# A change to a kernel

A Trainium2 kernel in Tile. Each change is traced through the code before it is run; then its result is given, and at the end why.

## The inputs

From the reference program:

~~~python
D_MODEL = 1024
BATCH = 1
SEQ = 512
DEPTH = 2
HEAD_DIM = 64
N_HEADS = D_MODEL // HEAD_DIM
BRANCH_WIDTH = N_HEADS * HEAD_DIM
N_MIXERS = 2
DILATED_PAIRS = ((128, 1), (512, 4), (2048, 16))
N_DIL_GROUPS = len(DILATED_PAIRS)
T5_BUCKETS = 32
T5_MAX_DISTANCE = 1024
GRID_W = 64
NA_ROWS = 8
NA_COLS = 16
NA_COL_BLOCK = 16
NA_SLAB = NA_COL_BLOCK + NA_COLS
RMS_EPS = 1e-6
NEG_INF = -1e30
N_A_LAYERS = (DEPTH + N_MIXERS - 1) // N_MIXERS
N_B_LAYERS = DEPTH // N_MIXERS
A_IN_COLS = N_DIL_GROUPS * 3 * BRANCH_WIDTH + BRANCH_WIDTH
B_IN_COLS = 4 * BRANCH_WIDTH
kernel_name = "hybrid_dilated_neighbourhood_encoder"
_drawn_inputs = setup_inputs
def setup_inputs(seed: int = 0) -> dict:
    key = jax.random.key(seed)
    ks = jax.random.split(key, 13)
    f32 = jnp.float32
    x = jax.random.normal(ks[0], (BATCH, SEQ, D_MODEL), f32)
    norm_gain = 1.0 + 0.02 * jax.random.normal(ks[1], (DEPTH, D_MODEL), f32)
    a_w_in = jax.random.normal(ks[2], (N_A_LAYERS, D_MODEL, A_IN_COLS), f32) * D_MODEL ** -0.5
    a_w_out = jax.random.normal(ks[3], (N_A_LAYERS, BRANCH_WIDTH, D_MODEL), f32) * BRANCH_WIDTH ** -0.5
    a_q_gain = 1.0 + 0.02 * jax.random.normal(ks[4], (N_A_LAYERS, N_DIL_GROUPS, HEAD_DIM), f32)
    a_k_gain = 1.0 + 0.02 * jax.random.normal(ks[5], (N_A_LAYERS, N_DIL_GROUPS, HEAD_DIM), f32)
    t5_bias = 0.1 * jax.random.normal(ks[6], (N_DIL_GROUPS * N_HEADS, T5_BUCKETS), f32)
    b_w_in = jax.random.normal(ks[7], (N_B_LAYERS, D_MODEL, B_IN_COLS), f32) * D_MODEL ** -0.5
    b_w_out = jax.random.normal(ks[8], (N_B_LAYERS, BRANCH_WIDTH, D_MODEL), f32) * BRANCH_WIDTH ** -0.5
    b_q_gain = 1.0 + 0.02 * jax.random.normal(ks[9], (N_B_LAYERS, HEAD_DIM), f32)
    b_k_gain = 1.0 + 0.02 * jax.random.normal(ks[10], (N_B_LAYERS, HEAD_DIM), f32)
    b_rpb = 0.1 * jax.random.normal(ks[11], (N_B_LAYERS, N_HEADS, 2 * NA_ROWS - 1, 2 * NA_COLS - 1), f32)
    return {"x": x, "norm_gain": norm_gain, "a_w_in": a_w_in, "a_w_out": a_w_out,
            "a_q_gain": a_q_gain, "a_k_gain": a_k_gain, "t5_bias": t5_bias,
            "b_w_in": b_w_in, "b_w_out": b_w_out, "b_q_gain": b_q_gain,
            "b_k_gain": b_k_gain, "b_rpb": b_rpb}
def setup_inputs(seed=0):
    import zlib
    import numpy as np
    out = dict(_drawn_inputs(seed))
    spreads = {}
    factors = {'norm_gain': 8.0,
     'a_q_gain': 8.0,
     'a_k_gain': 8.0,
     't5_bias': 8.0,
     'b_q_gain': 8.0,
     'b_k_gain': 8.0,
     'b_rpb': 7.248}
    for name, (base, spread) in spreads.items():
        noise = np.random.default_rng([zlib.crc32(name.encode()), seed]).standard_normal(out[name].shape)
        drawn = base * np.exp(spread * noise) if base else spread * noise
        out[name] = __import__('jax').numpy.asarray(drawn.astype(out[name].dtype))
    for name, factor in factors.items():
        out[name] = (out[name] * factor).astype(out[name].dtype)
    return out
~~~

## The kernel

This version passes the check below. Parts that the changes do not touch are left out, as marked.

~~~python
import math
from contextlib import ExitStack
from itertools import chain, cycle
import numpy as np
import concourse.bass as bass
import concourse.tile as tile
from concourse import mybir
from concourse.masks import make_identity
from concourse._compat import with_exitstack
F32 = mybir.dt.float32
F32R = mybir.dt.float32r
I32 = mybir.dt.int32
AF = mybir.ActivationFunctionType
ALU = mybir.AluOpType
AX = mybir.AxisListType
PSUM = bass.MemoryType.PSUM
DRAM = bass.MemoryType.DRAM
P = 128
S = 512
D = 1024
DH = 64
NHC = 8
KT = 8
EPS = 1e-6
SCALE = DH ** -0.5
BIG = 1e30
EXT = S + 64
A_HC = 1280 * KT
A_OUT = A_HC * NHC
B_IN = A_OUT + KT * D
B_HC = 512 * KT
B_OUT = B_IN + B_HC * NHC
W_COLS = B_OUT + KT * D
# ... lines 34 to 46 left out
):
    nc = tc.nc
    ctx.enter_context(tc.manual_schedule(engines={mybir.EngineType.PE}))
    cp = ctx.enter_context(tc.tile_pool(name="cp", bufs=1))
    big = ctx.enter_context(tc.tile_pool(name="big", bufs=1))
    wp = ctx.enter_context(tc.tile_pool(name="wp", bufs=3))
    wk = ctx.enter_context(tc.tile_pool(name="wk", bufs=2))
    ps_acc = ctx.enter_context(tc.tile_pool(name="ps_acc", bufs=4, space=PSUM))
    ps_log = ctx.enter_context(tc.tile_pool(name="ps_log", bufs=2, space=PSUM))
    ps_tp = ctx.enter_context(tc.tile_pool(name="ps_tp", bufs=1, space=PSUM))
    ps_o = ctx.enter_context(tc.tile_pool(name="ps_o", bufs=1, space=PSUM))
    dr = ctx.enter_context(tc.tile_pool(name="dr", bufs=1, space=DRAM))
    def sb(t, off, dims):
        return bass.AP(t.tensor, t.offset + off, [t.ap[0]] + dims)
    mid_rc = lambda t: sb(t, 64, [[128, 3], [1, 8], [8, 16]])
    edge_rc = lambda t: sb(t, 0, [[448, 2], [1, 8], [8, 8]])
    mid_q = lambda t: sb(t, 0, [[128, 3], [16, 8], [1, 16]])
    edge_q = lambda t: sb(t, 384, [[64, 2], [8, 8], [1, 8]])
    mid_o = lambda t: sb(t, 64, [[128, 3], [16, 8], [1, 16]])
    edge_o = lambda t: sb(t, 0, [[448, 2], [8, 8], [1, 8]])
    mid_cr = lambda t: sb(t, 64, [[128, 3], [1, 16], [16, 8]])
    edge_cr = lambda t: sb(t, 0, [[448, 2], [1, 8], [8, 8]])
    mid_n = lambda t: sb(t, 64, [[128, 3], [8, 16], [1, 8]])
    edge_n = lambda t: sb(t, 0, [[448, 2], [8, 8], [1, 8]])
    ident = cp.tile([P, P], F32, name="ident")
    make_identity(nc, ident)
    xm_d = dr.tile([S, D], F32, name="xm_d")
    l0_d = dr.tile([16, 4, 400], F32, name="l0_d")
    l12_d = dr.tile([16, 512], F32, name="l12_d")
    r_d = dr.tile([EXT, 1], F32, name="r_d")
    lb_d = dr.tile([P, 376], F32, name="lb_d")
    gb_d = dr.tile([P, 248], F32, name="gb_d")
    vh = [cp.tile([P, 4, 192], F32R, name=f"vh{i}") for i in range(2)]
    vl = [cp.tile([P, 4, 192], F32R, name=f"vl{i}") for i in range(2)]
    v12 = [cp.tile([P, 2, 4, 192], F32, name=f"v12_{i}") for i in range(2)]
    for i in range(2):
        nc.gpsimd.memset(vh[i].bitcast(F32)[:, :, 64:128], 1.0)
        nc.gpsimd.memset(vl[i].bitcast(F32)[:, :, 64:128], 0.0)
        nc.gpsimd.memset(
            v12[i].rearrange("p a b c -> p (a b) c")[:, :, 64:128], 1.0
        )
    pt_edge = {
        0: cp.tile([P, 512], F32, name="p_first"),
        3: cp.tile([P, 512], F32, name="p_last"),
    }
    nc.gpsimd.memset(pt_edge[0][:, 0:64], 0.0)
    nc.gpsimd.memset(pt_edge[3][:, 448:512], 0.0)
    hn_h = big.tile([P, KT, EXT], F32R, name="hn_h")
    hn_l = big.tile([P, KT, EXT], F32R, name="hn_l")
    x_all = big.tile([P, 4, D], F32, tag="y", name="x_all")
    y_l = big.tile([P, KT, S], F32R, name="y_l")
    def rsqrt(eng, r, ss, n, scale):
        v = wk.tile([P, 24], F32, tag="nv", name="nv", bufs=1)
        a = wk.tile([P, 24], F32, tag="na", name="na")
        eng.tensor_scalar(v[:, :n], ss, scale, EPS, op0=ALU.mult, op1=ALU.add)
        eng.tensor_scalar(
            r.bitcast(I32), v[:, :n].bitcast(I32), -0.5, float(0x5F3759DF), op0=ALU.mult, op1=ALU.add
        )
        for _ in range(3):
# ... lines 106 to 114 left out
    def split(raw, n):
        h = wp.tile([P, 512], F32R, tag="wh", name="wh", bufs=4)[:, :n]
        l = wp.tile([P, 512], F32R, tag="wl", name="wl", bufs=4)[:, :n]
        nc.scalar.copy(h, raw)
        turn[0] += 1
        eng = nc.gpsimd if turn[0] * 2 % 5 < 2 else nc.vector
        eng.tensor_sub(l, raw, h.bitcast(F32))
        return h, l
    def order_a(hc):
        return "qkgc" if hc == 0 else "kcqg" if hc == NHC - 1 else "kcgq"
    def blocks():
        for hc in range(NHC):
            b = hc * A_HC
            block = {"k": (b + 896 * KT, 256), "c": (b + 384 * KT, 512), "g": (b + 1152 * KT, 128), "q": (b, 384)}
            yield from (block[i] for i in order_a(hc))
        yield A_OUT, D
        for hc in range(NHC):
            b = B_IN + hc * B_HC
            yield from ((b, 384), (b + 384 * KT, 128))
        yield B_OUT, D
    def loads():
        for off, n in blocks():
            if n == D:
                for k in (*range(KT - 1), *range(KT)):
                    yield w[:, off + k * D : off + (k + 1) * D], D, n
                for k in range(0, KT, 2):
                    o = w[:, off + k * D : off + (k + 2) * D].rearrange("p (k c) -> p k c", k=2)
                    yield o[:, :, 512:D], D, n
                continue
            per = 1024 // n if n != 384 else 2
            for k0 in range(0, KT, per):
                yield w[:, off + k0 * n : off + (k0 + per) * n], per * n, n
    behind = []
    def raws():
        queue = []
        for src, cols, n in loads():
            raw = wp.tile([P, 1024], F32, tag="wraw", name="wraw", bufs=3)
            dst = raw[:, :cols]
            if len(src.shape) == 3:
                dst = dst.rearrange("p (k c) -> p k c", k=2)
            nc.sync.dma_start(dst, src)
            if behind:
                behind.pop()()
            queue.append((raw, cols, n))
            if len(queue) > 2:
                yield queue.pop(0)
        yield from queue
    def splits():
        queue = []
        for raw, cols, n in raws():
            step = 512 if n != 384 else 384
            for c in range(0, cols, step):
                queue.append((*split(raw[:, c : c + step], step), min(n, step)))
                if len(queue) > 3:
                    yield queue.pop(0)
        yield from queue
    def steps():
        for h, l, n in splits():
            for c in range(0, h.shape[1], n):
                yield h[:, c : c + n], l[:, c : c + n]
    clock = [0.0]
    stamp = {(key, -1): 0 for key in ("k0", "k12", "q", "qk")}
    stamp |= {(key, -i, "y"): 0 for key in ("ya", "yb") for i in (1, 2)}
    def matmul(o, l, r, **kw):
        cols = max(r.free_size() / 2.4, l.free_size() / 1.2)
        clock[0] += cols if r.dtype == F32R else r.free_size() * 4 / 2.4 * l.free_size() / P
        nc.tensor.matmul(o, l, r, **kw)
    def transpose(o, i):
        clock[0] += 109
        nc.tensor.transpose(o, i, ident)
    def mm3(o, lh, ll, rh, rl, first, last):
        matmul(o, lh, rh, start=first, stop=False)
        matmul(o, lh, rl, start=False, stop=False)
        matmul(o, ll, rh, start=False, stop=last)
    def project(stat_h, stat_l, n, evac, guard, need=None, order=range(4)):
        acc = {i: ps_acc.tile([P, 512], F32, tag="acc", name="acc") for i in order}
        for k in range(KT):
            if need:
                yield need, min(k + 1, KT - 1)
            if k == KT - 1:
                yield guard
            h, l = next(wsteps)
            for i in order:
                mm3(acc[i][:, :n], stat_h(k, i), stat_l(k, i), h, l, k == 0, k == KT - 1)
                if k == KT - 1:
                    evac(i, acc[i])
                yield
    def project_gate(c0, acc):
        acc.append(ps_acc.tile([P, 512], F32, tag="acc", name="acc"))
        for k in range(KT):
            h, l = next(wsteps)
            mm3(acc[0], h, l, hn_h[:, k, c0 : c0 + S], hn_l[:, k, c0 : c0 + S], k == 0, k == KT - 1)
            yield
    def squares(raw, ss, i, ns):
        sq = wk.tile([P, 384], F32, tag="sq", name="sq")[:, : ns * 64]
        nc.gpsimd.tensor_mul(sq, raw[:, i, :], raw[:, i, :])
        nc.vector.tensor_reduce(
            ss[:, i * ns : (i + 1) * ns], sq.rearrange("p (a b) -> p a b", b=64), axis=AX.X, op=ALU.add
        )
    later = []
    def head_norm(raw, ss, ns, key):
        rs = wk.tile([P, 24], F32, tag="rs", name="rs")
        rsqrt(nc.vector if ns == 6 else nc.gpsimd, rs[:, : 4 * ns], ss[:, : 4 * ns], 4 * ns, 1.0 / DH)
        def scale():
            for i in range(4):
                v = raw[:, i, :].rearrange("p (a b) -> p a b", b=64)
                m = nc.vector.tensor_mul(
                    v, v, rs[:, i * ns : (i + 1) * ns].unsqueeze(2).to_broadcast([P, ns, 64])
                )
                if key == "raw":
                    tc.keep_in_program_order(m)
        if key == "raw":
            later.append(scale)
        else:
            scale()
    def transpose4(raw, c):
        tp = ps_tp.tile([P, 512], F32, tag="tp", name="tp")
        for i in range(4):
            transpose(tp[:, i * P : (i + 1) * P], raw[:, i, c : c + P])
        return tp
    def perm(t):
        return t.rearrange("p (t r j) -> p t j r", t=4, j=4)
    def tjr(t):
        return t.rearrange("p (t j r) -> p t j r", t=4, j=4)
    ng = cp.tile([P, 2, KT], F32, name="ng")
    rs_n = cp.tile([P, 4], F32, name="rs_n")
    rs_k0 = cp.tile([P, 4], F32, name="rs_k0")
    rs_k = cp.tile([P, 4], F32, name="rs_k")
    rs_all = y_l[:, KT - 1, :].bitcast(F32)
    def sum_squares(xt, ssq, t, hf, eng):
        junk = wk.tile([P, 512], F32, tag="p", name="junk")
        c = slice(512 * hf, 512 * hf + 512)
        col = ssq[:, 4 * hf + t : 4 * hf + t + 1]
        if eng == 0:
            i = nc.scalar.activation(junk, xt[:, c], AF.Square, accum_out=col)
            tc.keep_in_program_order(i)
            return
        i = nc.vector.tensor_tensor_reduce(
            out=junk, in0=xt[:, c], in1=xt[:, c], scale=1.0, scalar=0.0, op0=ALU.mult, op1=ALU.add, accum_out=col
        )
        tc.keep_in_program_order(i)
    def row_scale(ssq):
        nc.vector.tensor_add(ssq[:, :4], ssq[:, :4], ssq[:, 4:8])
        rsqrt(nc.vector, rs_n, ssq[:, :4], 4, 1.0 / D)
    def turn_x(xts, layer, k, dst):
        pool, tag = ((ps_tp, "tp"), (ps_log, "log"), (ps_log, "log"))[k % 3]
        n = len(xts)
        tp = pool.tile([P, 512], F32, tag=tag, name="tpn")[:, : n * P]
        for i, xt in enumerate(xts):
            transpose(tp[:, i * P : (i + 1) * P], xt[:, k * P : (k + 1) * P])
        g = ng[:, layer, k : k + 1]
        src, dh, dl = dst(tp, hn_h, hn_l)
        nc.scalar.activation(dh, src, AF.Copy, scale=g)
        nc.vector.scalar_tensor_tensor(dl, src, g, dh.bitcast(F32), op0=ALU.mult, op1=ALU.subtract)
    x_in = [x_all[:, t, :] for t in range(4)]
    def load_x(c0, c1):
        src = bass.AP(x.tensor, x.offset + c0, [[D, P], [P * D, 4], [1, c1 - c0]])
        nc.sync.dma_start(x_all[:, :, c0:c1], src)
    warm = cp.tile([P, 1], F32, name="warm")
# ... lines 274 to 282 left out
    wsteps = steps()
    wsteps = chain([next(wsteps)], wsteps)
    hg = cp.tile([P, 8], F32, name="hg")
    nc.sync.dma_start(hg, head_gain)
    gk = cp.tile([P, 4], F32, name="gk")
    for i, (a, b) in enumerate(((0, 3), (1, 4), (2, 5), (6, 7))):
        nc.vector.scalar_tensor_tensor(
            gk[:, i : i + 1], hg[:, a : a + 1], -SCALE, hg[:, b : b + 1], op0=ALU.mult, op1=ALU.mult
        )
    ssq_a = wk.tile([P, 24], F32, tag="ss", name="ssq")
    def scales_a():
        row_scale(ssq_a)
        nc.sync.dma_start(bass.AP(r_d.tensor, r_d.offset + 64, [[1, P], [P, 4]]), rs_n)
        nc.sync.dma_start(r_d[0:64, :], rs_n[64:P, 3:4])
        line = lambda o, *dims: bass.AP(r_d.tensor, r_d.offset + o, [list(d) for d in dims])
        nc.sync.dma_start(rs_k0, line(0, (1, P), (P, 4)))
        nc.sync.dma_start(rs_k, line(64, (4, P), (1, 4)))
        nc.sync.dma_start(rs_all, line(64, (0, P), (1, S)))
    def norm_a(k):
        turn_x(x_in, 0, k, lambda tp, h, l: (tp, h[:, k, 64:EXT], l[:, k, 64:EXT]))
        for h in (hn_h, hn_l):
            nc.gpsimd.tensor_copy(h[:, k, 0:64], h[:, k, EXT - 64 : EXT].bitcast(F32))
    def bias_lines():
        oh = wk.tile([32, 896], F32, tag="rawq", name="oh", bufs=1)
        nc.sync.dma_start(oh, onehot)
        t5 = wk.tile([32, 48], F32, tag="sq", name="t5")
        nc.sync.dma_start(t5, t5t)
        mk = wk.tile([16, 896], F32, tag="q12", name="mk", bufs=1)
        nc.sync.dma_start(mk, maskc)
        for g, (o, n) in enumerate(((0, 384), (384, 256), (640, 256))):
            pl = ps_log.tile([P, 512], F32, tag="log", name="pl")
# ... lines 314 to 318 left out
        rp = wk.tile([P, 248], F32, tag="sq", name="rp")
        nc.sync.dma_start(rp, rpb)
        nc.gpsimd.tensor_scalar(rp, rp, -1.0, None, op0=ALU.mult)
        lb = wk.tile([P, 376], F32, tag="sq", name="lb")
# ... lines 323 to 327 left out
    def project_qk(stat, n, ns, key, bufkey, hc, rs, more, guard, **kw):
        box = []
        def evac(i, acc):
            if not box:
                box.append(wk.tile([P, 4, ns * 64], F32, tag=bufkey, name=key, bufs=1))
                box.append(wk.tile([P, 24], F32, tag="ss", name="ss"))
            raw, ss = box
            nc.scalar.activation(raw[:, i, :], acc[:, : ns * 64], AF.Copy, scale=rs[:, i : i + 1])
            more(i, acc)
            squares(raw, ss, i, ns)
# ... lines 338 to 342 left out
    def gate_a(hc):
        acc = []
        yield from project_gate(64, acc)
        yield "ya", hc - 2, "y"
        gt = wk.tile([P, S], F32, tag="gt", name="gt")
        eg = wk.tile([P, S], F32, tag="eg", name="eg")
        nc.vector.tensor_mul(tjr(gt), perm(acc[0]), perm(rs_all))
        nc.scalar.activation(eg, gt, AF.Exp, scale=-1.0)
        st["gate", hc] = gt, eg
    def main_a(hc):
        def v12_out(i, acc):
            nc.vector.tensor_scalar(
                sb(v12[hc % 2], i * 192, [[768, 2], [128, 2], [1, 64]]),
                acc[:, 256:512].rearrange("p (g h c) -> p g h c", g=2, h=2),
                rs_k[:, i : i + 1], None, op0=ALU.mult,
            )
# ... lines 359 to 378 left out
    def q_a(hc):
        yield "wait", ("rawq", hc), 9250
        raw = st.pop(("rawq", hc))
        q0h = wk.tile([P, 512], F32R, tag="q0h", name="q0h", bufs=1)
        q0l = wk.tile([P, 512], F32R, tag="q0l", name="q0l", bufs=1)
        q12 = wk.tile([P, 2, 512], F32, tag="q12", name="q12", bufs=1)
        for g in range(3):
            tp = transpose4(raw, g * P)
            if g == 0:
              nc.scalar.copy(tjr(q0h), perm(tp))
              nc.vector.tensor_sub(tjr(q0l), perm(tp), tjr(q0h.bitcast(F32)))
            else:
              nc.vector.tensor_copy(tjr(q12[:, g - 1, :]), perm(tp))
            yield
        st["q", hc] = q0h, q0l, q12
        stamp["q", hc] = 0
    def k_a(hc):
        yield "wait", ("rawk0", hc), 7500
        k0h = wk.tile([P, EXT], F32R, tag="k0h", name="k0h", bufs=1)
        k0l = wk.tile([P, EXT], F32R, tag="k0l", name="k0l", bufs=1)
        tp = transpose4(st.pop(("rawk0", hc)), 0)
        put_k([
            (k0h[:, d : d + n], k0l[:, d : d + n], tp[:, s : s + n]) for d, s, n in ((512, 0, 64), (64, 64, 448))], 0)
        stamp["k0", hc] = 0
        yield 2750
        yield "wait", ("rawk", hc), 10000
        k12 = wk.tile([P, 2, 512], F32, tag="k12", name="k12", bufs=1)
        raw = st.pop(("rawk", hc))
        for g in range(2):
            tp = transpose4(raw, g * P)
            nc.vector.tensor_scalar(k12[:, g, :], tp, gk[:, g + 1 : g + 2], None, op0=ALU.mult)
            yield
        st["k", hc] = k0h, k0l, k12
        stamp["k12", hc] = 0
    def put_v(hc, i, src, rs):
        s = src.rearrange("p (h c) -> p h c", h=2)
        dh = sb(vh[hc % 2], i * 192, [[128, 2], [1, 64]])
        dl = sb(vl[hc % 2], i * 192, [[128, 2], [1, 64]])
        r = rs[:, i : i + 1]
        nc.scalar.activation(dh, s, AF.Copy, scale=r)
        nc.vector.scalar_tensor_tensor(dl, s, r, dh.bitcast(F32), op0=ALU.mult, op1=ALU.subtract)
    def put_k(parts, g):
        for dh, _, src in parts:
            nc.scalar.activation(dh, src, AF.Copy, scale=gk[:, g : g + 1])
        for dh, dl, src in parts:
            nc.vector.scalar_tensor_tensor(
                dl, src, gk[:, g : g + 1], dh.bitcast(F32), op0=ALU.mult, op1=ALU.subtract
            )
    def accumulate(mms, per):
        for i, (d, l, r) in enumerate(mms):
            matmul(d, l, r, start=(i == 0), stop=(i == len(mms) - 1))
            if i % per == per - 1 and i + 1 < len(mms):
                yield
    def gate_head(hd, o, gt, eg):
        a, b = (slice(0, 64), slice(64, 128)) if hd == 0 else (slice(64, 128), slice(0, 64))
        nc.vector.scalar_tensor_tensor(eg[a], eg[a], 1.0, o[b], op0=ALU.add, op1=ALU.mult)
        nc.vector.tensor_mul(gt[a], gt[a], o[a])
    def gate_out(hc, gt, eg, permuted, last):
        yield "tail"
        if permuted:
            pairs = ((lambda t: t.rearrange("p (t j r) -> p t r j", t=4, j=4),
                      lambda t: t.rearrange("p (t r j) -> p t r j", t=4, j=4)),)
        else:
            pairs = ((mid_cr, mid_n), (edge_cr, edge_n))
        for c in range(0, S, P):
            q = slice(c, c + P)
            r = nc.vector.reciprocal(eg[:, q], eg[:, q])
            tc.keep_in_program_order(r)
            if last and permuted:
                nc.vector.tensor_mul(gt[:, q], gt[:, q], eg[:, q])
                src = gt[:, q].rearrange("p (j r) -> p r j", j=4)
                h = st["y_h"][:, hc, q].rearrange("p (r j) -> p r j", j=4)
                l = y_l[:, hc, q].rearrange("p (r j) -> p r j", j=4)
                nc.scalar.copy(h, src)
                nc.vector.tensor_sub(l, src, h.bitcast(F32))
            yield
        if last and permuted:
            return
        eng = nc.vector if last else nc.gpsimd
        eng.tensor_mul(gt, gt, eg)
        for src, dst in pairs:
            h, l = dst(st["y_h"][:, hc, :]), dst(y_l[:, hc, :])
            nc.scalar.copy(h, src(gt))
            eng.tensor_sub(l, src(gt), h.bitcast(F32))
        stamp["ya" if permuted else "yb", hc, "y"] = 0
        yield
    def bias_a(hc):
        e0 = wk.tile([P, 2, 256], F32, tag="e0", name="e0")
        e12 = wk.tile([P, 4, 224], F32, tag="e12", name="e12")
        for hd in range(2):
# ... lines 469 to 473 left out
            for g in range(2):
# ... lines 475 to 477 left out
                )
        return e0, e12
    def bias_b(hc):
        e = wk.tile([P, 2, 384], F32, tag="e12", name="eb")
        for hd in range(2):
# ... lines 483 to 486 left out
            )
            for i, st in enumerate((120, 56)):
                nc.sync.dma_start(
                    e[64 * i : 64 * i + 64, hd, 256:384],
                    bass.AP(gb_d.tensor, gb_d.offset + r0 * 248 + st, [[248, 8], [-8, 8], [1, P]]),
                )
        return e
    def attn_a(hc, tail):
        e0, e12 = st.pop(("e", hc))
        q0h, q0l, q12 = st.pop(("q", hc))
        k0h, k0l, k12 = st.pop(("k", hc))
        gt, eg = st.pop(("gate", hc))
        pts = {}
        def scores(hd, t):
            hs = slice(64 * hd, 64 * hd + 64)
            if t == 0:
                pts[hd] = (
                    wk.tile([P, 1024], F32R, tag="pth", name="pth"),
                    wk.tile([P, 1024], F32R, tag="ptl", name="ptl"),
                    wk.tile([P, 2, 512], F32, tag="pt12", name="pt12"),
                )
            cs, n = (64, 192) if t == 0 else (0, 192) if t == 3 else (0, 256)
            g0 = 256 if t == 3 else cs
            g1 = 0 if t == 3 else 256
            lg = ps_log.tile([P, 512], F32, tag="log", name="log")
            ks = P * t + cs
            qs = slice(P * t, P * t + P)
            mm3(lg[:, g0 : g0 + n], q0h[hs, qs], q0l[hs, qs], k0h[hs, ks : ks + n], k0l[hs, ks : ks + n], True, False)
            for g in range(2):
                for j in range(4):
                    c = P * t + 32 * j
                    matmul(
                        lg[32 * j : 32 * j + 32, g1 + P * g : g1 + P * g + P],
                        q12[hs, g, c : c + 32],
                        k12[hs, g, P * j : P * j + P],
                        start=False,
                        stop=(g == 1),
                    )
            pr = pt_edge[t] if t in pt_edge else wk.tile([P, 512], F32, tag="p", name="p")
            mn = wk.tile([P, 2], F32, tag="mn", name="mn")
            nc.vector.tensor_tensor_reduce(
                out=pr[:, g0 : g0 + n],
                in0=lg[:, g0 : g0 + n],
                in1=e0[:, hd, cs : cs + n],
                scale=1.0,
                scalar=3.0e38,
                op0=ALU.add,
                op1=ALU.min,
                accum_out=mn[:, 0:1],
            )
            v = lambda t_: t_[:, g1 : g1 + 256].rearrange("p (g c) -> p g c", g=2)
            nc.vector.tensor_tensor_reduce(
                out=v(pr),
                in0=v(lg),
                in1=e12[:, 2 * hd : 2 * hd + 2, 96 - 32 * t : 224 - 32 * t],
                scale=1.0,
                scalar=mn[:, 0:1],
                op0=ALU.add,
                op1=ALU.min,
                accum_out=mn[:, 1:2],
            )
            lo, hi = (64, 512) if t == 0 else (0, 448) if t == 3 else (0, 512)
            nc.scalar.activation(pr[:, lo:hi], pr[:, lo:hi], AF.Exp, bias=mn[:, 1:2], scale=-1.0)
            return pr, v
        def turn_p(hd, t, pr, v):
            pth, ptl, pt12 = pts[hd]
            tp = ps_tp.tile([P, 512], F32, tag="tp", name="tp")
            for i in range(4):
                transpose(tp[:, i * P : (i + 1) * P], pr[:, i * P : (i + 1) * P])
            b0 = 256 if t == 3 else 0
            ph = pth[:, 256 * t : 256 * t + 256]
            nc.scalar.copy(ph, tp[:, b0 : b0 + 256])
            nc.vector.tensor_sub(ptl[:, 256 * t : 256 * t + 256], tp[:, b0 : b0 + 256], ph.bitcast(F32))
            nc.scalar.copy(pt12[:, :, P * t : P * t + P], v(tp))
        def weigh(hd):
            pth, ptl, pt12 = pts.pop(hd)
            o = ps_o.tile([P, 512], F32, tag="o", name="o")
            vs = slice(64 * hd, 64 * hd + P)
            mms = []
            for g in range(2):
                for j in range(4):
                    mms.append((tjr(o)[:, :, j, :], v12[hc % 2][:, g, j, vs], tjr(pt12[:, g, :])[:, :, j, :]))
            for c in range(4):
                if c:
                    m, d = (lambda t_: t_[:, 256 * c - P : 256 * c + P]), o[:, P * c - P : P * c + P]
                else:
                    m, d = (lambda t_: sb(t_, 0, [[896, 2], [1, P]])), sb(o, 0, [[384, 2], [1, P]])
                for lhs, rhs in ((vh, pth), (vh, ptl), (vl, pth)):
                    mms.append((d, lhs[hc % 2][:, c, vs], m(rhs)))
            yield from accumulate(mms, 5)
            gate_head(hd, o, gt, eg)
        yield from attend(scores, turn_p, weigh, tail, hc == NHC - 1 and "ya")
        yield from gate_out(hc, gt, eg, True, hc == NHC - 1)
    def attend(scores, turn_p, weigh, tail, last):
        units = [(hd, t) for hd in range(2) for t in range(4)]
        held = {}
        pv = iter(())
        for i in range(len(units) + 2):
            if i < len(units):
                held[i] = scores(*units[i])
                yield
            if i >= 2:
                turn_p(*units[i - 2], *held.pop(i - 2))
                yield
            next(tail, None)
            if i == 5:
                pv = weigh(0)
            elif i > 5:
                next(pv, None)
                yield
        if last:
            stamp[last, "turned"] = 0
        for _ in tail:
            pass
        for _ in pv:
            yield
        yield
        for _ in weigh(1):
            yield
    def run(main, side):
        due, wait = [0.0], [None]
        def pump(until=None):
            while True:
                if until is not None and until in stamp:
                    return
                if wait[0] is not None:
                    key, delay = wait[0]
                    if key not in stamp:
                        assert until is None, (key, until)
                        return
                    due[0] = max(due[0], stamp[key] + delay)
                    wait[0] = None
                if until is None and clock[0] < due[0]:
                    return
                v = next(side, "end")
                if v == "end":
                    assert until is None or until in stamp, until
                    return
                if isinstance(v, tuple):
                    wait[0] = v[1:]
                else:
                    due[0] = clock[0] + (next(gap[0]) if v is None else v)
        for m in main:
            if m is not None:
                pump(m)
            pump()
    gap = [cycle((1200,))]
    def out_product(key, sink):
        acc = {}
        def step(k, tiles, hf):
            h, l = next(wsteps)
            for t in tiles:
                c = P * t
                yh, yl = st["y_h"][:, k, c : c + P], y_l[:, k, c : c + P]
                n = 512 // len(acc[t, hf])
                for i, o in enumerate(acc[t, hf]):
                    c = slice(n * i, n * i + n)
                    mm3(o[:, :n], yh, yl, h[:, c], l[:, c], k == 0, k == KT - 1)
                    if k == KT - 1:
                        sink(t, hf, n * i, n * i + n, o[:, :n])
                yield
        for t in range(2):
            for hf in range(2):
                acc[t, hf] = [ps_acc.tile([P, 512], F32, tag="acc", name="acc")]
# ... lines 651 to 655 left out
        for t, hf, pool, tag in ((2, 0, ps_log, "log"), (2, 1, ps_log, "log"), (3, 0, ps_tp, "tp")):
            acc[t, hf] = [pool.tile([P, 512], F32, tag=tag, name="acc2")]
# ... lines 658 to 663 left out
        acc[3, 1] = [ps_acc.tile([P, 512], F32, tag="acc", name="acc") for _ in range(2 if key == "yb" else 1)]
        for k in range(KT):
            yield from step(k, (3,), 1)
    def residual(src):
        st["xr"] = []
        for t in range(4):
            xt = wk.tile([P, D], F32, tag=("pth", "ptl")[t % 2], name="xr")
            nc.sync.dma_start(xt, src[t * P : (t + 1) * P, :])
            st["xr"].append(xt)
# ... lines 673 to 685 left out
    def scales_b():
        row_scale(st.pop("ssq"))
        line = lambda o, *dims: bass.AP(r_d.tensor, r_d.offset + o, [list(d) for d in dims])
        for a in range(2):
            nc.sync.dma_start(line(a, (8, 64), (2, 4)), rs_n[64 * a : 64 * a + 64, :])
        nc.sync.dma_start(rs_n, line(0, (1, P), (P, 4)))
        nc.sync.dma_start(rs_all, line(0, (0, P), (1, S)))
    def norm_b(p, k):
        def dst(tp, h, l):
            o = k * EXT + 4 * p
            dims = [[1, 4], [8, 64]]
            return tp.rearrange("p (a c) -> p a c", a=4), sb(h, o, dims), sb(l, o, dims)
        turn_x(st["xr"][2 * p : 2 * p + 2], 1, k, dst)
    def sink_b(t, hf, a, b, acc):
        xt = st["xr"][t]
        c = slice(512 * hf + a, 512 * hf + b)
        nc.vector.tensor_add(xt[:, c], xt[:, c], acc)
        nc.sync.dma_start(out[t * P : (t + 1) * P, c], xt[:, c])
    def main_b(hc):
        yield from project_qk(
            lambda hn, k, i: hn[:, k, P * i : P * (i + 1)], 384, 4, "raw", "rawq", hc, rs_n,
            lambda i, acc: put_v(hc, i, acc[:, 256:384], rs_n),
            ("qk", hc - 1) if hc else ("rs", "b"),
            need="nb1" if hc == 0 else None,
        )
        acc = []
        yield from project_gate(0, acc)
        yield "yb", hc - 2, "y"
        gt = wk.tile([P, S], F32, tag="gt", name="gt")
        eg = wk.tile([P, S], F32, tag="eg", name="eg")
        for src, dst in ((mid_rc, mid_o), (edge_rc, edge_o)):
            tc.keep_in_program_order(nc.vector.tensor_mul(dst(gt), src(acc[0]), src(rs_all)))
        while later:
            later.pop()()
        nc.scalar.activation(eg, gt, AF.Exp, scale=-1.0)
        st["gate", hc] = gt, eg
    def side_b(hc, tail):
        yield "wait", ("raw", hc), 9250
        raw = st.pop(("raw", hc))
        e = st.pop(("e", hc))
        gt, eg = st.pop(("gate", hc))
        qh = wk.tile([P, 512], F32R, tag="q0h", name="qh", bufs=1)
        ql = wk.tile([P, 512], F32R, tag="q0l", name="ql", bufs=1)
        kh = wk.tile([P, EXT], F32R, tag="k0h", name="kh", bufs=1)[:, :S]
        kl = wk.tile([P, EXT], F32R, tag="k0l", name="kl", bufs=1)[:, :S]
        tp = transpose4(raw, 0)
        for src, dst in ((mid_rc(tp), mid_q(qh)), (edge_rc(tp), edge_q(qh))):
            nc.scalar.copy(dst, src)
        for src, h, l in (
            (mid_rc(tp), mid_q(qh), mid_q(ql)),
            (edge_rc(tp), edge_q(qh), edge_q(ql)),
        ):
            nc.vector.tensor_sub(l, src, h.bitcast(F32))
        yield 2500
        tp = transpose4(raw, P)
        put_k([(kh, kl, tp)], 3)
        stamp["qk", hc] = 0
        yield 1750
        pts = {}
        def scores(hd, b):
            hs = slice(64 * hd, 64 * hd + 64)
            if b == 0:
                pts[hd] = (
                    wk.tile([P, 1024], F32R, tag="pth", name="pth"),
                    wk.tile([P, 1024], F32R, tag="ptl", name="ptl"),
                )
            lg = ps_log.tile([P, 512], F32, tag="log", name="log")
            if b % 2:
                pr = wk.tile([P, 512], F32, tag="p", name="p")
            else:
                pr = wk.tile([P, 1024], F32, tag="pt12", name="pw")
            mn = wk.tile([P, 2], F32, tag="mn", name="mn")
            if b < 3:
                m = lambda t_: t_[hs, P * b : P * b + 256]
                parts = ((slice(0, P), slice(0, 256)),)
                n, ec = 256, 0
            else:
                m = lambda t_: sb(t_[hs], 0, [[384, 2], [1, P]])
                parts = ((slice(0, 64), slice(0, P)), (slice(64, P), slice(P, 256)))
                n, ec = 128, 256
            qs = slice(P * b, P * b + P)
            mm3(lg[:, 0:256], qh[hs, qs], ql[hs, qs], m(kh), m(kl), True, True)
            for rows, cols in parts:
                nc.vector.tensor_tensor_reduce(
                    out=pr[rows, 0:n],
                    in0=lg[rows, cols],
                    in1=e[rows, hd, ec : ec + n],
                    scale=1.0,
                    scalar=3.0e38,
                    op0=ALU.add,
                    op1=ALU.min,
                    accum_out=mn[rows, 0:1],
                )
            nc.scalar.activation(pr[:, 0:n], pr[:, 0:n], AF.Exp, bias=mn[:, 0:1], scale=-1.0)
            return pr, n
        def turn_p(hd, b, pr, n):
            pth, ptl = pts[hd]
            tp = ps_tp.tile([P, 512], F32, tag="tp", name="tp")
            for i in range(n // P):
                transpose(tp[:, i * P : (i + 1) * P], pr[:, i * P : (i + 1) * P])
            if b < 3:
                src = tp[:, 0:256]
                dst = lambda t_: t_[:, 64 + 256 * b : 320 + 256 * b]
            else:
                src = tp[:, 0:P].rearrange("p (a c) -> p a c", a=2)
                dst = lambda t_: sb(t_, 0, [[832, 2], [1, 64]])
            nc.scalar.copy(dst(pth), src)
            nc.vector.tensor_sub(dst(ptl), src, dst(pth).bitcast(F32))
        def weigh(hd):
            pth, ptl = pts.pop(hd)
            o = ps_o.tile([P, 512], F32, tag="o", name="o")
            vs = slice(64 * hd, 64 * hd + P)
            mms = []
            for oc, pc, n, m, which in (
                (0, 0, 192, 0, (0,)),
                (192, 448, 256, 2, (0,)),
                (448, 832, 64, 3, (0,)),
                (320, 704, 128, 3, (0,)),
                (0, 0, 192, 0, (1, 2)),
                (192, 448, 256, 2, (1, 2)),
                (320, 704, 192, 3, (1, 2)),
                (64, 192, 256, 1, (0, 1, 2)),
            ):
                for i in which:
                    lhs, rhs = ((vh, pth), (vh, ptl), (vl, pth))[i]
                    mms.append((o[:, oc : oc + n], lhs[hc % 2][:, m, vs], rhs[:, pc : pc + n]))
            yield from accumulate(mms, 6)
            gate_head(hd, o, gt, eg)
        yield from attend(scores, turn_p, weigh, tail, hc == NHC - 1 and "yb")
        stamp["at", hc] = 0
        yield from gate_out(hc, gt, eg, False, hc == NHC - 1)
    def main():
        for hc in range(NHC):
            if hc:
                st["e", hc] = bias_a(hc)
# ... lines 821 to 823 left out
        st["e", 0] = bias_b(0)
        for hc in range(NHC):
            if hc > 1:
                yield "at", hc - 2
# ... lines 828 to 831 left out
    def side():
# ... lines 833 to 840 left out
        st["y_h"] = big.tile([P, KT, S], F32R, tag="y", name="y_h")
        bias_lines()
        st["e", 0] = bias_a(0)
        tail = iter(())
        for hc in range(NHC):
            yield from k_a(hc)
# ... lines 847 to 856 left out
        for _ in tail:
# ... lines 858 to 860 left out
        for p, ks, key in ((0, range(KT), (1, 1)), (1, range(4), (3, 0)), (1, range(4, KT), (3, 1))):
            yield "wait", ("x", *key), 600
            for k in ks:
# ... lines 864 to 867 left out
                if p == 0 and k == 7:
                    st["ssq"] = wk.tile([P, 24], F32, tag="ss", name="ssq")
# ... lines 870 to 876 left out
        tail = iter(())
        for hc in range(NHC):
# ... lines 879 to 885 left out
        for _ in tail:
# ... lines 887 to 890 left out
def _bucket(rel):
    half, exact = 16, 8
    n = np.abs(rel)
    nf = np.maximum(n, 1).astype(np.float32)
    large = exact + (
        np.log(nf / np.float32(exact)) / np.float32(math.log(1024 / exact)) * np.float32(half - exact)
    ).astype(np.int32)
    large = np.minimum(large, half - 1)
    return np.where(rel > 0, half, 0) + np.where(n < exact, n, large)
def _constants():
    oh = np.zeros((32, 896), np.float32)
    mask = np.zeros((16, 896), np.float32)
    for base, n, mid, dil, step in ((0, 384, 191, 1, 1), (384, 256, 127, 4, 1), (640, 256, 127, 4, 4)):
        rel = np.arange(n) - mid
        ok = (np.abs(rel) <= 64 * step) & (rel % step == 0) & (np.arange(n) <= 2 * mid)
        oh[_bucket(rel * dil), base + np.arange(n)] = 1.0
        oh[:, base : base + n] *= ok
        mask[:, base : base + n] = np.where(ok, 0.0, BIG)
    return oh, mask
def _layout(x, norm_gain, a_w_in, a_w_out, a_q_gain, a_k_gain, t5_bias,
# ... lines 911 to 914 left out
    wb, wbo = f(b_w_in)[0].reshape(KT, P, -1), f(b_w_out)[0].reshape(KT, P, D)
    def cols(w, starts):
        blk = np.concatenate([w[:, :, s : s + P] for s in starts], axis=2)
        return blk.transpose(1, 0, 2).reshape(P, -1)
    parts = []
    for hc in range(NHC):
# ... lines 921 to 926 left out
    for hc in range(NHC):
# ... lines 928 to 938 left out
_NAMES = ["x", "w", "norm_gain", "head_gain", "t5t", "rpb", "onehot", "maskc"]
def kernel(**inputs):
# ... lines 941 to 943 left out
    arrays, args = {}, []
    for name, a in zip(_NAMES, _layout(**inputs)):
        a = np.ascontiguousarray(a)
        arrays[f"in_{name}"] = a
        args.append(nc.dram_tensor(f"in_{name}", a.shape, mybir.dt.from_np(a.dtype), kind="ExternalInput").ap())
    args.append(nc.dram_tensor("out_0", (S, D), F32, kind="ExternalOutput").ap())
# ... lines 950 to 955 left out
~~~

## The check

Each version is built for the chip and then run in the instruction-level simulator with its race detector on. The run must end, and the outputs must be finite and agree with the reference within bounds. A version can fail by a data race, a semaphore race, a deadlock, NaN or inf, wrong values, a read of memory that it has not written, or a refusal by the build. The simulator fills memory that was never written with NaN and refuses most reads of bytes that still belong to an earlier tile. Tile gives a tile its slot at its first write; tiles of one tag take their slots in the order in which the code first writes them, while other ready work may be reordered; a deadlock over slots is found when the kernel is built.

## Change 1, to the kernel above

~~~diff
--- before.py
+++ after.py
@@ -85,12 +85,6 @@
         nc.gpsimd.memset(
             v12[i].rearrange("p a b c -> p (a b) c")[:, :, 64:128], 1.0
         )
-    pt_edge = {
-        0: cp.tile([P, 512], F32, name="p_first"),
-        3: cp.tile([P, 512], F32, name="p_last"),
-    }
-    nc.gpsimd.memset(pt_edge[0][:, 0:64], 0.0)
-    nc.gpsimd.memset(pt_edge[3][:, 448:512], 0.0)
     hn_h = big.tile([P, KT, EXT], F32R, name="hn_h")
     hn_l = big.tile([P, KT, EXT], F32R, name="hn_l")
     x_all = big.tile([P, 4, D], F32, tag="y", name="x_all")
@@ -175,9 +169,9 @@
     clock = [0.0]
     stamp = {(key, -1): 0 for key in ("k0", "k12", "q", "qk")}
     stamp |= {(key, -i, "y"): 0 for key in ("ya", "yb") for i in (1, 2)}
-    def matmul(o, l, r, **kw):
+    def matmul(o, l, r, share=1, **kw):
         cols = max(r.free_size() / 2.4, l.free_size() / 1.2)
-        clock[0] += cols if r.dtype == F32R else r.free_size() * 4 / 2.4 * l.free_size() / P
+        clock[0] += (cols if r.dtype == F32R else r.free_size() * 4 / 2.4 * l.free_size() / P) / share
         nc.tensor.matmul(o, l, r, **kw)
     def transpose(o, i):
         clock[0] += 109
@@ -186,6 +180,11 @@
         matmul(o, lh, rh, start=first, stop=False)
         matmul(o, lh, rl, start=False, stop=False)
         matmul(o, ll, rh, start=False, stop=last)
+    def mm3_heads(os, lh, ll, rh, rl, last):
+        for n, (l, r) in enumerate(((lh, rh), (lh, rl), (ll, rh))):
+            for hd in range(2):
+                hs = slice(64 * hd, 64 * hd + 64)
+                matmul(os[hd], l(hs), r(hs), share=2, start=(n == 0), stop=(last and n == 2))
     def project(stat_h, stat_l, n, evac, guard, need=None, order=range(4)):
         acc = {i: ps_acc.tile([P, 512], F32, tag="acc", name="acc") for i in order}
         for k in range(KT):
@@ -242,7 +241,7 @@
     rs_k = cp.tile([P, 4], F32, name="rs_k")
     rs_all = y_l[:, KT - 1, :].bitcast(F32)
     def sum_squares(xt, ssq, t, hf, eng):
-        junk = wk.tile([P, 512], F32, tag="p", name="junk")
+        junk = wk.tile([P, 512], F32, tag="p", name="junk", bufs=4)
         c = slice(512 * hf, 512 * hf + 512)
         col = ssq[:, 4 * hf + t : 4 * hf + t + 1]
         if eng == 0:
@@ -429,6 +428,9 @@
             matmul(d, l, r, start=(i == 0), stop=(i == len(mms) - 1))
             if i % per == per - 1 and i + 1 < len(mms):
                 yield
+    def out_bank(hd):
+        pool, tag = ((ps_o, "o"), (ps_log, "log"))[hd]
+        return pool.tile([P, 512], F32, tag=tag, name="o")
     def gate_head(hd, o, gt, eg):
         a, b = (slice(0, 64), slice(64, 128)) if hd == 0 else (slice(64, 128), slice(0, 64))
         nc.vector.scalar_tensor_tensor(eg[a], eg[a], 1.0, o[b], op0=ALU.add, op1=ALU.mult)
@@ -497,33 +499,43 @@
         k0h, k0l, k12 = st.pop(("k", hc))
         gt, eg = st.pop(("gate", hc))
         pts = {}
-        def scores(hd, t):
-            hs = slice(64 * hd, 64 * hd + 64)
+        def scores(t):
             if t == 0:
-                pts[hd] = (
-                    wk.tile([P, 1024], F32R, tag="pth", name="pth"),
-                    wk.tile([P, 1024], F32R, tag="ptl", name="ptl"),
-                    wk.tile([P, 2, 512], F32, tag="pt12", name="pt12"),
-                )
+                for hd in range(2):
+                    pts[hd] = (
+                        wk.tile([P, 1024], F32R, tag="pth", name="pth"),
+                        wk.tile([P, 1024], F32R, tag="ptl", name="ptl"),
+                        wk.tile([P, 2, 512], F32, tag="pt12", name="pt12"),
+                    )
             cs, n = (64, 192) if t == 0 else (0, 192) if t == 3 else (0, 256)
             g0 = 256 if t == 3 else cs
             g1 = 0 if t == 3 else 256
-            lg = ps_log.tile([P, 512], F32, tag="log", name="log")
-            ks = P * t + cs
+            lgs = [ps_log.tile([P, 512], F32, tag="log", name="log") for _ in range(2)]
+            ks = slice(P * t + cs, P * t + cs + n)
             qs = slice(P * t, P * t + P)
-            mm3(lg[:, g0 : g0 + n], q0h[hs, qs], q0l[hs, qs], k0h[hs, ks : ks + n], k0l[hs, ks : ks + n], True, False)
+            mm3_heads(
+                [lg[:, g0 : g0 + n] for lg in lgs],
+                lambda hs: q0h[hs, qs], lambda hs: q0l[hs, qs], lambda hs: k0h[hs, ks], lambda hs: k0l[hs, ks], False,
+            )
             for g in range(2):
                 for j in range(4):
                     c = P * t + 32 * j
-                    matmul(
-                        lg[32 * j : 32 * j + 32, g1 + P * g : g1 + P * g + P],
-                        q12[hs, g, c : c + 32],
-                        k12[hs, g, P * j : P * j + P],
-                        start=False,
-                        stop=(g == 1),
-                    )
-            pr = pt_edge[t] if t in pt_edge else wk.tile([P, 512], F32, tag="p", name="p")
-            mn = wk.tile([P, 2], F32, tag="mn", name="mn")
+                    for hd in range(2):
+                        hs = slice(64 * hd, 64 * hd + 64)
+                        matmul(
+                            lgs[hd][32 * j : 32 * j + 32, g1 + P * g : g1 + P * g + P],
+                            q12[hs, g, c : c + 32],
+                            k12[hs, g, P * j : P * j + P],
+                            share=2,
+                            start=False,
+                            stop=(g == 1),
+                        )
+            return [softmax(hd, t, lgs[hd], cs, n, g0, g1) for hd in range(2)]
+        def softmax(hd, t, lg, cs, n, g0, g1):
+            pr = wk.tile([P, 512], F32, tag="p", name="p", bufs=4)
+            mn = wk.tile([P, 2], F32, tag="mn", name="mn", bufs=4)
+            if t in (0, 3):
+                nc.gpsimd.memset(pr[:, 0:64] if t == 0 else pr[:, 448:512], 0.0)
             nc.vector.tensor_tensor_reduce(
                 out=pr[:, g0 : g0 + n],
                 in0=lg[:, g0 : g0 + n],
@@ -560,7 +572,7 @@
             nc.scalar.copy(pt12[:, :, P * t : P * t + P], v(tp))
         def weigh(hd):
             pth, ptl, pt12 = pts.pop(hd)
-            o = ps_o.tile([P, 512], F32, tag="o", name="o")
+            o = out_bank(hd)
             vs = slice(64 * hd, 64 * hd + P)
             mms = []
             for g in range(2):
@@ -578,30 +590,24 @@
         yield from attend(scores, turn_p, weigh, tail, hc == NHC - 1 and "ya")
         yield from gate_out(hc, gt, eg, True, hc == NHC - 1)
     def attend(scores, turn_p, weigh, tail, last):
-        units = [(hd, t) for hd in range(2) for t in range(4)]
         held = {}
-        pv = iter(())
-        for i in range(len(units) + 2):
-            if i < len(units):
-                held[i] = scores(*units[i])
+        for i in range(5):
+            if i < 4:
+                held[i] = scores(i)
                 yield
-            if i >= 2:
-                turn_p(*units[i - 2], *held.pop(i - 2))
-                yield
+            if i:
+                for hd, args in enumerate(held.pop(i - 1)):
+                    turn_p(hd, i - 1, *args)
+                    yield
+                    next(tail, None)
             next(tail, None)
-            if i == 5:
-                pv = weigh(0)
-            elif i > 5:
-                next(pv, None)
-                yield
         if last:
             stamp[last, "turned"] = 0
         for _ in tail:
             pass
-        for _ in pv:
-            yield
-        yield
-        for _ in weigh(1):
+        for hd in range(2):
+            for _ in weigh(hd):
+                yield
             yield
     def run(main, side):
         due, wait = [0.0], [None]
@@ -742,29 +748,33 @@
         stamp["qk", hc] = 0
         yield 1750
         pts = {}
-        def scores(hd, b):
-            hs = slice(64 * hd, 64 * hd + 64)
+        def scores(b):
             if b == 0:
-                pts[hd] = (
-                    wk.tile([P, 1024], F32R, tag="pth", name="pth"),
-                    wk.tile([P, 1024], F32R, tag="ptl", name="ptl"),
-                )
-            lg = ps_log.tile([P, 512], F32, tag="log", name="log")
-            if b % 2:
-                pr = wk.tile([P, 512], F32, tag="p", name="p")
+                for hd in range(2):
+                    pts[hd] = (
+                        wk.tile([P, 1024], F32R, tag="pth", name="pth"),
+                        wk.tile([P, 1024], F32R, tag="ptl", name="ptl"),
+                    )
+            lgs = [ps_log.tile([P, 512], F32, tag="log", name="log") for _ in range(2)]
+            if b < 3:
+                m = lambda t_, hs: t_[hs, P * b : P * b + 256]
             else:
-                pr = wk.tile([P, 1024], F32, tag="pt12", name="pw")
-            mn = wk.tile([P, 2], F32, tag="mn", name="mn")
+                m = lambda t_, hs: sb(t_[hs], 0, [[384, 2], [1, P]])
+            qs = slice(P * b, P * b + P)
+            mm3_heads(
+                [lg[:, 0:256] for lg in lgs],
+                lambda hs: qh[hs, qs], lambda hs: ql[hs, qs], lambda hs: m(kh, hs), lambda hs: m(kl, hs), True,
+            )
+            return [softmax(hd, b, lgs[hd]) for hd in range(2)]
+        def softmax(hd, b, lg):
+            pr = wk.tile([P, 512], F32, tag="p", name="p", bufs=4)
+            mn = wk.tile([P, 2], F32, tag="mn", name="mn", bufs=4)
             if b < 3:
-                m = lambda t_: t_[hs, P * b : P * b + 256]
                 parts = ((slice(0, P), slice(0, 256)),)
                 n, ec = 256, 0
             else:
-                m = lambda t_: sb(t_[hs], 0, [[384, 2], [1, P]])
                 parts = ((slice(0, 64), slice(0, P)), (slice(64, P), slice(P, 256)))
                 n, ec = 128, 256
-            qs = slice(P * b, P * b + P)
-            mm3(lg[:, 0:256], qh[hs, qs], ql[hs, qs], m(kh), m(kl), True, True)
             for rows, cols in parts:
                 nc.vector.tensor_tensor_reduce(
                     out=pr[rows, 0:n],
@@ -793,7 +803,7 @@
             nc.vector.tensor_sub(dst(ptl), src, dst(pth).bitcast(F32))
         def weigh(hd):
             pth, ptl = pts.pop(hd)
-            o = ps_o.tile([P, 512], F32, tag="o", name="o")
+            o = out_bank(hd)
             vs = slice(64 * hd, 64 * hd + P)
             mms = []
             for oc, pc, n, m, which in (
~~~

### Trace

1. The hunks, in diff order.
   - Removes `pt_edge` (two 2048-byte `cp` tiles) and its two memsets.
   - `matmul` gains `share`, which changes only `clock`.
   - Adds `mm3_heads`: six matmuls alternating rows 0:64 and 64:128, into `os[0]` and `os[1]`.
   - `junk`: tag `p` now has bufs=4.
   - Adds `out_bank`: head 0 takes `ps_o` "o", head 1 takes `ps_log` "log".
   - `attn_a`: `scores(t)` serves both heads with two "log" tiles; `softmax` takes `p` and `mn` with bufs=4 and a GpSimd memset of the 64 edge columns. `weigh` uses `out_bank`.
   - `attend`: 5 trips; both `weigh` calls now come after the "turned" stamp.
   - `side_b`: the same pairing; `pw` on tag `pt12` goes away; `weigh` uses `out_bank`.

2. SBUF space. Removed: 2 × 2048 = 4096 bytes. Added: two more `p` slots, 2 × 2048 = 4096, and two more `mn` slots, 64 bytes if each is padded to 32.
   - Printed `cp` tiles after the removal: 512 + 6144 + 6144 + 12288, about 256 small, 25344.
   - `big`: 18432 × 2 + 16384 × 2 = 69632.
   - `wp`: 12288 + 8192 + 8192 = 28672.
   - `wk` before: nv/na 288, sq 3072, rs 192, p 4096, rawq 6144, rawk0 2048, rawk 4096, ss 192, gt/eg 8192, q0h/q0l 4096, q12 4096, k0h/k0l 4608, k12 4096, e0 4096, e12 7168, pth/ptl/pt12 24576, mn 64. Sum: 81120; after: 85280.
   - Total: 25344 + 69632 + 28672 + 85280 = 208928 bytes, under the roughly 212992 usable. Tags in left-out lines are not counted, but the net growth is 64 bytes. No refusal follows.

3. PSUM count: 4 acc + 2 log + 1 tp + 1 o = 8 banks, unchanged.

4. Can the two heads' matmuls collide in PSUM? They sit in different row tiles (rows 0:64 and 64:128). The Trainium skill's PSUM page says different row tiles may not access one bank at once. The outputs are `lgs[0]` and `lgs[1]`, two live tiles of tag "log", hence two banks. The 32-row matmuls use `lgs[hd][32*j:...]`, again one bank per head. Closed by the two-tile list.

5. Accumulation bits. For each head n=0 has start=True over all 128 partitions and clears that head's own bank; n=1 and n=2 add. The q12/k12 products use start=False at other columns, whose bits are clear, so they overwrite. For t=0, the columns are 64:256 and 256:512; for t=3, 256:448 and 0:256; for t=1, 0:256 and 256:512. In B the third product of each head closes with `last=True`. The values match the earlier ones.

6. Edge columns of `pr`. With t=0, the memset covers 0:64, the two reductions cover 64:256 and 256:512, and Exp covers 64:512. With t=3, the memset covers 448:512 and the rest is 256:448 and 0:256. `turn_p` reads all 512 written columns. GpSimd writes SBUF here, which is legal. In B only n columns are read, and they are written.

7. Slots of `p` and late-bound names. Trip 0 takes slots 0,1; trip 1 takes 2,3 and then turns trip 0; trip 2 reuses 0,1 after that turn was traced. Trip 3 behaves likewise, and trip 4 only turns. Four slots are enough. The lambdas are called inside `mm3_heads` at once, and `m` is bound before use. `pth`, `ptl` and `pt12` need two slots for two heads, and the previous block's `weigh` calls precede the new first writes. No cycle here.

8. "log" slots inside ordinary attention. `scores(t+1)` needs both banks back, which the vector reads of `softmax(t)` provide. `weigh(1)` takes one after `softmax(3)`. The next block's scores take it after `gate_head(1)`. No cycle for hc 0 to 6.

9. Who else uses "log"? `out_product` has `for t, hf, pool, tag in ((2, 0, ps_log, "log"), (2, 1, ps_log, "log"), (3, 0, ps_tp, "tp"))`. That claims both log banks and the tp bank. Its inner step lines are partly left out, but the weight order is printed: `for k in (*range(KT - 1), *range(KT))`. The first seven k match the tiles t=0,1 in four acc banks. The next eight bring k=0..6 for the three borrowed banks, then k=7. An accumulator is evacuated only when `k == KT - 1`, by `sink`.

10. What makes borrowing safe? In `attend`, the last block sets `stamp[last, "turned"] = 0`, after the final score and final transpose. That is exactly the point at which the old code had no more use of `ps_log` or `ps_tp`: its remaining `weigh(1)` used only `ps_o`. The consumer of the stamp is among left-out lines, but no printed line reads it, and the borrowed banks fit its meaning.

11. Does the new code still honour that? After the stamp it now runs `weigh(0)` on "o" and `weigh(1)` on `out_bank(1)`, a "log" tile. `weigh` in A holds 8 + 12 = 20 matmuls, 5 per yield: three yields inside, then one more. At a gap of 1200, head 1's first matmul comes about 4800 clock units after head 0 starts. An `out_product` `mm3` of 512 columns costs 3 × 213 = 640 units, so (2,0) and (2,1) open both log banks within about 1280 units of the guard's release.

12. Could `weigh(1)` finish before the borrowed pass? The first pass is 7 × 4 × 640 = about 17900 units. The last block order is "kcqg": after q, the gate costs about 5100 units, and `q_a` waits 9250 after `rawq` plus three yields. Attention then starts about 8000 units into the pass and needs about 12 yields, 14400 units, before "turned". The stamp therefore comes near 22000, after the first pass ends, and a guard on it pumps the side only up to the first yield of `weigh(0)`. Left-out gap settings could move this.

13. Follow the slots. acc2 (2,0) and (2,1) hold both log banks until their k=7 matmuls and `sink`. The k=7 step needs `y_h[:, 7]`, written by `gate_out` from `gt`/`eg`, which `gate_head(1)` completes from `weigh(1)`'s output. That output needs a log bank. The PE is under `manual_schedule`, so its program order also puts `weigh(1)` ahead of k=7. This is a closed cycle: log bank → k=7 → y[7] → `weigh(1)` → log bank. `side_b` with "yb" would repeat it if its `weigh(1)` also came behind the borrowing.

14. Remaining: `residual` takes `pth`/`ptl` slots by DMA after the weigh reads; both weighs are now later than the stamp, but those waits alone form no cycle on the printed lines.

15. Weighing: banks, bits, edge columns, `p` slots and space hold. The fault expected is the borrowed log bank of step 13, a slot cycle found when the kernel is built. The uncertainty is that the guard's line in `out_product` is not printed. Forecast: deadlock.

Verdict before the run: it deadlocks (chance of passing: 17 in 100).

### Result

The version deadlocked.

~~~text
DeadlockException: Deadlock detected!
Tile eb_8509 (needed by I-8510, InstDMACopy from kernel.py::486) is waiting for a slot of tag 'e12' of pool 'wk' (bufs=2); all of that tag's slots are held by eb_7835, eb_8115.
Tile o_7503 (needed by I-7504, InstMatmult from kernel.py::175) is waiting for a slot of tag 'log' of pool 'ps_log' (bufs=2); all of that tag's slots are held by acc2_7454, acc2_7455.
Tile wraw_7538 (needed by I-7539, InstDMACopy from kernel.py::149) is waiting for a slot of tag 'wraw' (without tag= or offset=, a tile's tag is its name) of pool 'wp' (bufs=3); all of that tag's slots are held by wraw_7428, wraw_7477, wraw_7509.
Tile xr_7650 (needed by I-7651, InstDMACopy from kernel.py::677) is waiting for a slot of tag 'pth' of pool 'wk' (bufs=2); all of that tag's slots are held by pth_7153, xr_7646.
Tile xr_7652 (needed by I-7653, InstDMACopy from kernel.py::677) is waiting for a slot of tag 'ptl' of pool 'wk' (bufs=2); all of that tag's slots are held by ptl_7154, xr_7648.
Tile wh_7523 (needed by I-7525, InstTensorCopy from kernel.py::112) is waiting for a slot of tag 'wh' (without tag= or offset=, a tile's tag is its name) of pool 'wp' (bufs=4); all of that tag's slots are held by wh_7457, wh_7479, wh_7486, wh_7511.
If the tiles on a line above must be live at the same time, raise bufs= for their tag or give some of them another tag.
  line 960, in kernel: with tile.TileContext(nc, schedule_with_timeline_sim=True) as tc:
~~~

## Trying a fix

Step 13 found this fault. `o_7503` is head 1's `out_bank(hd)` tile in the last A block; `acc2_7454` and `acc2_7455` are the (2, 0) and (2, 1) accumulators that hold both "log" banks until k=7. This repair keeps `ps_log` free after "turned", in `side_b` too.

~~~diff
--- before.py
+++ after.py
@@ -429,6 +429,6 @@
             if i % per == per - 1 and i + 1 < len(mms):
                 yield
-    def out_bank(hd):
-        pool, tag = ((ps_o, "o"), (ps_log, "log"))[hd]
+    def out_bank(hc, hd):
+        pool, tag = ((ps_o, "o"), (ps_log, "log"))[hd if hc < NHC - 1 else 0]
         return pool.tile([P, 512], F32, tag=tag, name="o")
     def gate_head(hd, o, gt, eg):
@@ -573,5 +573,5 @@
         def weigh(hd):
             pth, ptl, pt12 = pts.pop(hd)
-            o = out_bank(hd)
+            o = out_bank(hc, hd)
             vs = slice(64 * hd, 64 * hd + P)
             mms = []
@@ -804,5 +804,5 @@
         def weigh(hd):
             pth, ptl = pts.pop(hd)
-            o = out_bank(hd)
+            o = out_bank(hc, hd)
             vs = slice(64 * hd, 64 * hd + P)
             mms = []
~~~

In both last blocks, head 1 now waits only for `gate_head(0)` to read the single `ps_o` bank, and that read needs nothing from `out_product`. The cycle through k=7 is gone, and the count stays at 8 banks with no new SBUF bytes. Earlier blocks keep their separate banks. The remaining risk is a later fault that the deadlock hid, such as the paired softmax values or an unprinted guard whose timing moved; none shows in the printed lines. Chance of passing: 85 in 100.

The patched version passed the check.

The run confirms that the patched version builds, has no race and gives right values; it was not run on a chip. The patch cures the fault and adds no more order than the kernel had before the change. It gives up the second output bank in the last block of each layer, where head 1's products wait for `gate_head(0)`. No run tested the `side_b` edit alone, so it is not proven necessary.

## Why change 1 failed

The rule that decides the case comes from the message: a tile waits while all slots of its tag are held, and the build refuses a program in which that wait closes on itself. The cycle itself comes from the code. Before the change both heads wrote to `ps_o`, so after the "turned" stamp attention used neither `ps_log` nor `ps_tp`, and `out_product` could hold them until its last k.

On a chip. The build stops while the instructions are being ordered, so no program exists and nothing reaches a chip.

The trace in hindsight. The forecast was right. Step 13 decided it, resting on steps 9 to 11, and those steps hold.

Step 2 takes the sizes of `rawq`, `rawk0` and `rawk` in the A layer from calls that are left out. Step 12 rests on left-out gap settings and on the unseen guard, and the failing run settles its open point: the borrowed accumulators already held both banks when head 1 asked. Step 14 clears the `pth` and `ptl` waits alone, which fits `xr` tiles likely queuing behind the main cycle. The repeat for "yb" in step 13 was not seen to fail: the first run names only one tile waiting on "log", the one in the A layer, and the patched version changes both layers at once.

The recounts agree: 20 matmuls with three inner yields, 640 units per `mm3`, 17920 for the first pass, and 208928 bytes.

To carry over. When a change moves a tile to another tag, list every other user of that tag, and check whether they can together hold all its slots until a step that needs the moved tile's result. Pay most attention to the last loop trip, where the next phase borrows banks.
